# A change to a kernel

A Trainium2 kernel in raw Bass for eight cores. Each change is traced through the code before it is run; then its result is given, and at the end why.

## The inputs

From the reference program:

~~~python
D_MODEL = 1024
BATCH = 1
SEQ = 1024
DEPTH = 1
CTX_LEN = 256
GRID_W = 64
POOL_WIDTH = D_MODEL
POOL_GROUPS = 4
POOL_GROUP_DIM = POOL_WIDTH // POOL_GROUPS
POOL_WINDOWS = (2, 4, 8, 16)
N_HEADS = 16
QK_NOPE = 128
QK_ROPE = 64
V_DIM = 128
Q_LORA = 256
KV_LORA = 128
MLA_WIDTH = N_HEADS * V_DIM
ROPE_THETA = 10000.0
Q_BLOCK = 128
NORM_EPS = 1e-6
IN_SPLITS = (POOL_WIDTH, POOL_WIDTH, Q_LORA, KV_LORA + QK_ROPE, MLA_WIDTH, D_MODEL, D_MODEL)
IN_WIDTH = sum(IN_SPLITS)
kernel_name = "hybrid_pool_mla_prefix_dit_block"
_drawn_inputs = setup_inputs
def setup_inputs(seed: int = 0) -> dict:
    key = jax.random.key(seed)
    ks = jax.random.split(key, 20)
    f32 = jnp.float32
    n = lambda k, shape, s: jax.random.normal(k, shape, f32) * s
    return {
        "x": n(ks[0], (BATCH, SEQ, D_MODEL), 1.0),
        "c": n(ks[1], (BATCH, D_MODEL), 1.0),
        "ctx": n(ks[2], (BATCH, CTX_LEN, D_MODEL), 1.0),
        "c_ctx": n(ks[3], (D_MODEL,), 1.0),
        "ada_w": n(ks[4], (DEPTH, D_MODEL, 3 * D_MODEL), D_MODEL ** -0.5),
        "ada_b": n(ks[5], (DEPTH, 3 * D_MODEL), 0.02),
        "norm_g": 1.0 + n(ks[6], (DEPTH, D_MODEL), 0.05),
        "w_in": n(ks[7], (DEPTH, D_MODEL, IN_WIDTH), D_MODEL ** -0.5),
        "b_gate": n(ks[8], (DEPTH, 2 * D_MODEL), 0.02),
        "w_pool": n(ks[9], (DEPTH, POOL_GROUPS, POOL_GROUP_DIM, POOL_GROUP_DIM), POOL_GROUP_DIM ** -0.5),
        "pool_scale": 1.0 + n(ks[10], (DEPTH, POOL_WIDTH), 0.1),
        "q_norm_g": 1.0 + n(ks[11], (DEPTH, Q_LORA), 0.05),
        "w_qb": n(ks[12], (DEPTH, Q_LORA, N_HEADS * (QK_NOPE + QK_ROPE)), Q_LORA ** -0.5),
        "kv_norm_g": 1.0 + n(ks[13], (DEPTH, KV_LORA), 0.05),
        "w_kvb": n(ks[14], (DEPTH, KV_LORA, N_HEADS * (QK_NOPE + V_DIM)), KV_LORA ** -0.5),
        "w_proj_pool": n(ks[15], (DEPTH, POOL_WIDTH, D_MODEL), POOL_WIDTH ** -0.5),
        "w_proj_mla": n(ks[16], (DEPTH, MLA_WIDTH, D_MODEL), MLA_WIDTH ** -0.5),
        "w_out": n(ks[17], (DEPTH, D_MODEL, D_MODEL), D_MODEL ** -0.5),
        "final_g": 1.0 + n(ks[18], (D_MODEL,), 0.05),
    }
def setup_inputs(seed=0):
    import zlib
    import numpy as np
    out = dict(_drawn_inputs(seed))
    spreads = {}
    factors = {'ctx': 8.0,
     'ada_b': 4.093,
     'norm_g': 2.679,
     'b_gate': 8.0,
     'q_norm_g': 8.0,
     'kv_norm_g': 8.0}
    for name, (base, spread) in spreads.items():
        noise = np.random.default_rng([zlib.crc32(name.encode()), seed]).standard_normal(out[name].shape)
        drawn = base * np.exp(spread * noise) if base else spread * noise
        out[name] = __import__('jax').numpy.asarray(drawn.astype(out[name].dtype))
    for name, factor in factors.items():
        out[name] = (out[name] * factor).astype(out[name].dtype)
    return out
~~~

## The kernel

This version passes the check below. Parts that the changes do not touch are left out, as marked.

~~~python
from contextlib import ExitStack
import numpy as np
import concourse.bass as bass
from concourse import mybir
F32 = mybir.dt.float32
F32R = mybir.dt.float32r
BF16 = mybir.dt.bfloat16
ACT = mybir.ActivationFunctionType
ALU = mybir.AluOpType
AX_X = mybir.AxisListType.X
CORES = 8
P = 128
D = 1024
KT = D // P
# ... lines 15 to 18 left out
NKT = XT + CT
# ... lines 20 to 26 left out
ROPE = 64
RH = ROPE // 2
VD = 128
QL = 256
QLT = QL // P
KVL = 128
KVW = KVL + ROPE
# ... lines 34 to 36 left out
HALO = max(WINDOWS) // 2
LO_ROWS = 32
HALO_ROWS = 2 * LO_ROWS
QKT = KT // 4
# ... lines 41 to 45 left out
O_GM = O_KV + KVW
# ... lines 47 to 59 left out
STEP_UNITS = [[("gm", 0)], [("mix", 0), ("gp", 0)], [("gp", 1)], [("gm", 1)], [("pp", 0)], [("pp", 1)],
              [("mp", 0)], [("pm", 0), ("pm", 1)], [("gm", 2)], [("mp", 1)], [("gm", 3)], [("pm", 2)], [("pm", 3)],
              [], [("mm", 0)], [("pm", 4), ("gate", 0), ("pm", 5), ("gate", 1)]]
TAIL_UNITS = [("mm", 1), ("pm", 6), ("pm", 7), ("wo", 0)]
HALVED = ("mm", 0)
UNIT_PIECES = {"gm": 2, "gp": 2, "mp": 2, "mm": 2, "pp": 2, "pm": 1, "mix": 1, "wo": 4, "gate": 0}
RAW_KINDS = ("scale", "shift", "x", "qn", "qr", "kb", "mix", "gate")
# ... lines 67 to 74 stand in the diff
    for units in STEP_UNITS + [TAIL_UNITS]:
        for kind, n in units:
            pieces += [(kind, n * UNIT_PIECES[kind] + j) for j in range(UNIT_PIECES[kind])]
            if (kind, n) in GATE_AFTER:
                pieces.append(("gate", GATE_AFTER[kind, n]))
    return pieces
PIECES = stream_order()
# ... lines 82 to 88 stand in the diff
HALF_AT = {p: n for n, p in enumerate(HALVES)}
def unit_pieces(unit):
    kind, n = unit
    return [(kind, n * UNIT_PIECES[kind] + j) for j in range(UNIT_PIECES[kind])]
def step_pieces(h):
    units = STEP_UNITS[h] if h < HEADS else TAIL_UNITS if h == HEADS else []
    pieces = [p for u in units for p in unit_pieces(u) if p in SPLIT_AT]
# ... lines 96 to 100 left out
POOL_LOW = {("qa", 0), ("u", 0), ("u", 1), ("u", 2)}
# ... lines 102 to 113 left out
def w_uses():
    uses = [("kv", t) for t in range(NKT - 1)] + [("qa", 0), ("kv", NKT - 1)]
# ... lines 116 to 142 left out
T_USES += [("qn", n) for n in range(HEADS // 4)] + [("q2", n) for n in range(HEADS // 4)]
T_AT = {u: n for n, u in enumerate(T_USES)}
T_PT = len(T_USES)
T_ELSEWHERE = [T_AT["win", n] for n in (2, 3)]
PT_CHUNKS = ((0, 4), (4, 8), (8, NKT))
LATENT_CHUNKS = PT_CHUNKS
# ... lines 149 to 155 stand in the diff
ROW_AT = {r: n for n, r in enumerate(ROWS)}
TANH = [u for u in W_USES if u[0] in ("gm", "gp", "mp", "mm")]
TANH_AT = {u: n for n, u in enumerate(TANH)}
TURNED = [u for u in W_USES if u[0] in ("zT", "zpT", "yT")]
TURNED_AT = {u: n for n, u in enumerate(TURNED)}
TURNED_KINDS = ("zT", "zpT", "yT")
# ... lines 162 to 174 left out
def build_program(nc, k):
    with ExitStack() as ctx:
# ... lines 177 to 190 left out
        gain = sb("gain", [P, KT, 2])
        ssq = sb("ssq", [P, NKT + 1])
        rms = sb("rms", [P, NKT + 1])
        rstd = sb("rstd", [P, NKT + 1])
# ... lines 195 to 215 left out
        with ExitStack() as place:
            hT = sb("hT", [P, KT, P], place=place)
        row = sb("row", [P, 2, BANK])
        with ExitStack() as place:
            wc = sb("wc", [P, KT, 2, KVW], F32R, place)
# ... lines 221 to 231 left out
        with ExitStack() as place:
            wkv = sb("wkv", [P, KT, KVW], place=place)
            kv = sb("kv", [P, NKT, KVW], place=place)
# ... lines 235 to 239 left out
        with ExitStack() as place:
            xr = sb("xr", [P, D], place=place)
            xh = sb("xh", [P, D], place=place)
        hTH = sb("hTH", [P, KT, P], F32R)
        hTL = sb("hTL", [P, KT, P], F32R)
        with ExitStack() as early:
            with ExitStack() as place:
                wx = sb("wx", [P, KT, 2, KVW], F32R, place)
# ... lines 248 to 252 left out
            sb("wx_place", [P, 2 * KT * KVW], place=early)
            with ExitStack() as place:
                wg = sb("wg", [P, KT, KVW], place=place)
# ... lines 256 to 260 left out
            xhH = sb("xhH", [P, D], F32R, early)
            win = sb("win", [P, 2, GROUPS * P], F32R, early)
            with ExitStack() as place:
                kvb = sb("kvb", [P, 2, KVW], place=place)
            qr = sb("qr", [P, HEADS, ROPE], place=early)
            qnT = sb("qnT", [P, QLT, P], place=early)
            with ExitStack() as place:
                junk = sb("junk", [P, D], BF16, place)
                qn = sb("qn", [P, QL], place=place)
                kvrow = sb("kvrow", [P, KVW], place=place)
# ... lines 271 to 322 left out
        dve_step = sem("dve_step")
# ... lines 324 to 333 left out
        wg_rdy = sem("wg_rdy")
        wgH_rdy = sem("wgH_rdy")
        wgL_rdy = sem("wgL_rdy")
        ssq_rdy = sem("ssq_rdy")
        rms_rdy = sem("rms_rdy")
# ... lines 339 to 341 left out
        xhL_rdy = sem("xhL_rdy")
# ... lines 343 to 352 left out
        hTH_rdy = sem("hTH_rdy")
        hTL_rdy = sem("hTL_rdy")
# ... lines 355 to 403 left out
        def wait_used(eng, p):
            kind, j = p
            if kind in ("scale", "shift"):
                eng.wait_ge(rows_ps, j + 1 + 4 * (kind == "shift"))
            elif kind == "qn":
                eng.wait_ge(t_ps, T_AT["qn", 2 * j + 1] + 1)
# ... lines 410 to 415 left out
            else:
                last = {"qr": 1, "mix": 1}.get(kind, j if kind in ("u", "qa", "pm") else j // 2)
# ... lines 418 to 436 left out
        def t_freed(n):
            return n + 1 - sum(1 for u in T_USES[:n + 1] if u[0] == "qn")
# ... lines 439 to 443 left out
        def turned_rows(m):
            place = (psO[:], psW[0][:], psW[1][:], s_bank(2))[m] if m < 4 else psO[:]
            return place[:, 0:2 * QKT]
# ... lines 447 to 452 left out
        def low_part(engine, p, parts=1):
            engine.wait_ge(hi_rdy, SPLIT_AT[p] + 1)
            step = PW // parts
            for c in range(0, PW, step):
                cols = slice(c, c + step)
                last = engine.tensor_tensor(lo(p)[:, cols], raw(p)[:, cols], hi(p)[:, cols].bitcast(F32), ALU.subtract)
            return last
        def l_dve_count(u):
            return min(u + 1, L_KR) + max(0, u + 1 - L_Q)
        @block.sync
        def _(sp):
            def piece(p):
                i = AT[p]
                if i >= NR:
# ... lines 467 to 473 stand in the diff
                        sp.wait_ge(gate_used, 2 * (j + 1))
                    else:
                        wait_used(sp, old)
                source = k.xk[p[1]] if p[0] == "x" else k.stream[STREAM_AT[p]]
                sp.dma_start(raw(p), source).then_inc(raw_in[i % NR], 16)
            def row_of(r):
                n = ROW_AT[r]
                if n == 0:
                    sp.wait_ge(hTL_rdy, 1)
                if n >= 2:
                    sp.wait_ge(w_free, W_AT[ROWS[n - 2]] + 1)
                sp.dma_start(row[:, n % 2, :], k.rows[n:n + 1, :].to_broadcast([P, BANK])).then_inc(row_in[n % 2], 16)
            sp.dma_start(vt[:], k.vt).then_inc(vt_in, 16)
            for p in PIECES:
# ... lines 488 to 494 stand in the diff
                    sp.dma_start(cinv[:], k.cinv).then_inc(tab_in, 16)
                if p == ("gm", 2):
                    sp.wait_ge(l_ps, L_END)
                    sp.dma_start(wv[:], k.wv).then_inc(wv_in, 16)
                if p == ("mix", 0):
                    row_of(("mix", 0))
# ... lines 501 to 503 left out
                if p == ("gate", 3):
                    wait_used(sp, ("pp", 3))
                    sp.dma_start(gate[:], k.gate_b.to_broadcast([P, D])).then_inc(gate_in, 16)
                piece(p)
            sp.wait_ge(pv_ps, PAIRS)
            sp.dma_start(xo[:], k.xk[0][:, 0:D]).then_inc(end_in, 16)
            sp.dma_start(fg[:], k.final_g.to_broadcast([P, D])).then_inc(end_in, 16)
            for c, half_rdy in enumerate((out0_rdy, out1_rdy)):
                sp.wait_ge(half_rdy, 1)
                cc = slice(c * BANK, (c + 1) * BANK)
                sp.dma_start(k.out[:, cc], resg[:, cc]).then_inc(out_done, 16)
            sp.wait_ge(out_done, 32)
        @block.gpsimd
        def _(pool):
            def low(p):
                if p in SPLIT_AT and lo_on_pool(p):
                    low_part(nc.gpsimd, p, POOL_PARTS).then_inc(lo_pool, 1)
            nc.gpsimd.memset(ones[:], 1.0).then_inc(ones_rdy, 1)
# ... lines 522 to 527 stand in the diff
            low(("qa", 0))
            low(("u", 0))
            low(("u", 1))
            pool.wait_ge(ctokH_rdy, 1)
            for t in range(0, NKT, 2):
                last = nc.gpsimd.tensor_tensor(ctokL[:, t:t + 2, :], cn[:, t:t + 2, :],
                                               ctokH[:, t:t + 2, :].bitcast(F32), ALU.subtract)
# ... lines 535 to 537 left out
            nc.gpsimd.tensor_tensor(q2[:, 0:half, 1, :], qr[:, 0:half, :], q2[:, 0:half, 0, :].bitcast(F32),
                                    ALU.subtract).then_inc(q2L_rdy, 1)
# ... lines 540 to 544 left out
        def _(act):
            settle = Settled(act, act_step)
            def copy(out, x, scale=1.0):
                return nc.scalar.activation(out, x, ACT.Copy, scale=scale)
            def high(p):
# ... lines 550 to 553 left out
                copy(hi(p), raw(p)).then_inc(hi_rdy, 1)
            def ada_rows(m):
                act.wait_ge(rows_ps, m + 1)
                j = m % 4
                if m == 4:
                    act.wait_ge(ada_ps, 4)
                copy(ada_row[:, j * GD:(j + 1) * GD], s_bank(j % 2 if m < 4 else 2)[:, 0:GD]).then_inc(rows_rdy, 1)
            def turned_x(n):
                act.wait_ge(t_ps, n + 1)
                if n >= XB:
                    act.wait_ge(w_ps, (n - XB) // 2 + 1)
                copy(xTH[:, n % XB, :], psT[n % 2][:]).then_inc(t_hi, 1)
            def windowed(pair):
                for n in range(4 * pair, 4 * pair + 4):
# ... lines 568 to 573 left out
                    for kt in (n % 4 * 2, n % 4 * 2 + 1):
                        nc.scalar.activation(gtH[:, :, kt, :], window_sums(n, kt), ACT.Identity, scale=gain[:, kt, 0:1]
                                             ).then_inc(gtH_rdy, 1)
            def latents_out(u):
                act.wait_ge(l_ps, u + 1)
                t0, t1 = LATENT_CHUNKS[u]
                copy(cTH[:, t0 * P:t1 * P], s_bank(u % 3)[:, 0:(t1 - t0) * P]).then_inc(l_act, 1)
            act.wait_ge(vt_in, 16)
            nc.scalar.activation(th_c[:].rearrange("p a j -> p j a"),
                                 vt[:, V_C:V_C + 2 * KT].rearrange("p (j a) -> p j a", j=2), ACT.Tanh, scale=0.5
# ... lines 584 to 586 left out
            ada_rows(0)
            for j in range(4):
                if j < 3:
                    ada_rows(j + 1)
                else:
                    turned_x(0)
                    turned_x(1)
                act.wait_ge(wg_rdy, j + 1)
                q = slice(j * QKT, (j + 1) * QKT)
                copy(wx[:, q, 0, :], wg[:, q, :]).then_inc(wgH_rdy, 1)
            def square(t):
                rows = P
                if t < NKT:
                    wait_raw(act, ("x", t // 2))
                    src = x_tile(t)
                else:
# ... lines 603 to 609 stand in the diff
                                     ).then_inc(ssq_rdy, 1)
            def root(t0, n, done):
                act.wait_ge(ssq_rdy, done)
                rows = P if t0 < NKT else HALO_ROWS
                nc.scalar.activation(rms[0:rows, t0:t0 + n], ssq[0:rows, t0:t0 + n], ACT.Sqrt, scale=1.0 / D,
                                     bias=eps[0:rows, 0:1]).then_inc(rms_rdy, 1)
            turned_x(2)
# ... lines 617 to 643 stand in the diff
            act.wait_ge(hT_rdy, 1)
            copy(hTH[:], hT[:]).then_inc(hTH_rdy, 1)
            high(("u", 0))
            act.wait_ge(kvb_ps, 1)
            copy(kvrow[0:2, :], psO[0:2, 0:KVW]).then_inc(kvrow_rdy, 1)
            act.wait_ge(w_ps, W_AT["qa", 0] + 1)
            settle(nc.scalar.activation(junk[:, 0:QL], bank(("qa", 0))[:, 0:QL], ACT.Square, accum_out=qss[:, 0:1]))
            nc.scalar.activation(qss[:, 1:2], qss[:, 0:1], ACT.Sqrt, scale=1.0 / QL, bias=eps[:, 0:1]
# ... lines 652 to 654 left out
            def query(n):
                act.wait_ge(t_ps, T_AT["qn", n] + 1)
                copy(qnope[:, 4 * n:4 * n + 4, :], psT[T_AT["qn", n] % 2][:].rearrange("p (a n) -> p a n", n=P)
# ... lines 658 to 663 left out
            nc.scalar.activation(lrms[:], lss[:], ACT.Sqrt, scale=1.0 / KVL, bias=eps[:, 0:1]).then_inc(lrms_rdy, 1)
            act.wait_ge(cn_rdy, 1)
            copy(ctokH[:], cn[:]).then_inc(ctokH_rdy, 1)
# ... lines 667 to 671 left out
            copy(krH[:], kr[:].unsqueeze(2).to_broadcast([P, NKT, 2, ROPE])).then_inc(krH_rdy, 1)
            high(("u", 2))
            for u in range(L_KR, L_Q):
                act.wait_ge(l_ps, u + 1)
                t0, b = 2 * (u - L_KR), s_bank(u % 3)
                copy(k2H[:, t0 * P:(t0 + 2) * P], b[:, 0:2 * P])
                copy(k2L[:, t0 * P:(t0 + 2) * P], b[:, 2 * P:4 * P]).then_inc(l_act, 1)
            for n in range(HEADS // 4):
                if n == 1:
                    act.wait_ge(qr_rdy, 2)
                    copy(q2[:, :, 0, :], qr[:]).then_inc(q2H_rdy, 1)
                u = L_Q + n
                act.wait_ge(l_ps, u + 1)
                nc.scalar.activation(qtH[:, 4 * n:4 * n + 4, :], s_bank(u % 3).rearrange("p (a n) -> p a n", a=4),
                                     ACT.Identity, scale=vt[:, V_KG:V_KG + 1]).then_inc(l_act, 1)
# ... lines 687 to 697 left out
            def turned_weights(h, c):
# ... lines 699 to 703 left out
                copy(ptH[:, t0:t1, (h % 2) * P:(h % 2 + 1) * P],
                     psT[(T_PT + n) % 2][:, 0:(t1 - t0) * P].rearrange("p (a n) -> p a n", n=P)).then_inc(t_hi, 1)
            def latent_out(pair):
# ... lines 707 to 709 left out
                nc.scalar.activation(olat[:], psO[:, 0:2 * P], ACT.Identity, scale=kgh[:, 0:1]).then_inc(olat_rdy, 1)
            def turned(use):
                act.wait_ge(w_ps, W_AT[use] + 1)
                copy(turned_tiles(use)[0], bank(use)[:].rearrange("p (a n) -> p a n", n=P)).then_inc(turnedH, 1)
            def tanh_of(use):
# ... lines 715 to 723 left out
                nc.scalar.activation(dst, src, ACT.Tanh, scale=0.5).then_inc(th_rdy, 1)
# ... lines 725 to 774 left out
            nc.scalar.activation(frms[:, 1:2], frms[:, 0:1], ACT.Sqrt, scale=1.0 / D, bias=eps[:, 0:1]
                                 ).then_inc(frms_rdy, 1)
            act.wait_ge(frms_rdy, 3)
            nc.scalar.activation(resg[:, BANK:D], resg[:, BANK:D], ACT.Identity, scale=frms[:, 2:3]
                                 ).then_inc(out1_rdy, 1)
        @block.vector
        def _(dve):
            settle = Settled(dve, dve_step)
            tt, stt, ts = nc.vector.tensor_tensor, nc.vector.scalar_tensor_tensor, nc.vector.tensor_scalar
            def sub_hi(out, x, h):
                return tt(out, x, h.bitcast(F32), ALU.subtract)
# ... lines 786 to 789 left out
            settle(nc.vector.memset(cond32[:], 0.0))
            dve.wait_ge(vt_in, 16)
            ts(qgs[:], vt[:, V_QG:V_QG + QLT], SCALE, None, ALU.mult)
            ts(kgh[:], vt[:, V_KG:V_KG + 1], 0.5, None, ALU.mult)
            dve.wait_ge(th_c_rdy, 1)
            stt(out=cond[:].rearrange("p a j -> p j a"), in0=th_c[:].rearrange("p a j -> p j a"), scalar=1.0,
                in1=vt[:, V_C:V_C + 2 * KT].rearrange("p (j a) -> p j a", j=2), op0=ALU.add, op1=ALU.mult
# ... lines 797 to 802 left out
            def turned_x(n):
                dve.wait_ge(t_hi, n + 1)
                sub_hi(xTL[:, n % XB, :], psT[n % 2][:], xTH[:, n % XB, :]).then_inc(t_free, 1)
            def modulation(m):
                dve.wait_ge(ada_ps, m + 1)
                q = slice(m % 4 * QKT, (m % 4 + 1) * QKT)
                bias = (V_SC if m < 4 else V_SH) + m % 4 * QKT
                out = (mod_scale if m < 4 else mod_shift)[:, q, :]
                parts = turned_rows(m).rearrange("p (a j) -> p a j", j=2)
                step = stt(out=out, in0=parts, scalar=0.5,
                           in1=vt[:, bias:bias + QKT].unsqueeze(2).to_broadcast([P, QKT, 2]), op0=ALU.mult,
# ... lines 814 to 817 left out
                settle(step)
                ng = V_NG + m * QKT
                stt(out=gain[:, q, :], in0=out, scalar=1.0,
                    in1=vt[:, ng:ng + QKT].unsqueeze(2).to_broadcast([P, QKT, 2]), op0=ALU.add, op1=ALU.mult
                    ).then_inc(scale_rdy, 1)
                dve.wait_ge(scale_rdy, m + 1)
# ... lines 824 to 837 stand in the diff
                    turned_x(1)
                modulation(j)
                gained_weights(j)
                gained_low(j)
            def latents_of(t):
                dve.wait_ge(w_ps, W_AT["kv", t] + 1)
                ps = bank(("kv", t))
                settle(ts(kv[:, t, :], ps[:, 0:KVW], rstd[:, t:t + 1], None, ALU.mult))
                stt(out=kv[:, t, :], in0=ps[:, KVW:2 * KVW], scalar=rstd[:, t:t + 1], in1=kv[:, t, :], op0=ALU.mult,
                    op1=ALU.add).then_inc(w_free, 1)
            def windowed(pair):
                for n in range(4 * pair, 4 * pair + 4):
                    dve.wait_ge(gtH_rdy, 2 * n + 2)
                    for kt in (n % 4 * 2, n % 4 * 2 + 1):
                        last = stt(out=gtL[:, :, kt, :], in0=window_sums(n, kt), scalar=gain[:, kt, 0:1],
                                   in1=gtH[:, :, kt, :].bitcast(F32), op0=ALU.mult, op1=ALU.subtract)
                    last.then_inc(win_free if pair else t_free, 1)
            def own_tokens(j):
                dve.wait_ge(shift_rdy, j + 1)
                for kt in range(j * QKT, (j + 1) * QKT):
                    last = ts(hT[:, kt, :], psS[:, kt * P:(kt + 1) * P], gain[:, kt, 0:1], mod_shift[:, kt, 0:1],
                              ALU.mult, ALU.add)
                if j == 3:
                    last.then_inc(hT_rdy, 1)
# ... lines 862 to 869 stand in the diff
            ts(xr[:], x_tile(0), rstd[:, 0:1], None, ALU.mult).then_inc(xr_rdy, 1)
# ... lines 871 to 909 stand in the diff
            ts(qn[:], bank(("qa", 0))[:, 0:QL], qss[:, 2:3], None, ALU.mult).then_inc(w_free, 1)
            dve.wait_ge(kvb_ps, 2)
            settle(nc.vector.tensor_copy(kvb[:].rearrange("p a n -> p (a n)"), s_bank(2)[:, 0:2 * KVW]))
            latents_of(NKT - 1)
            dve.wait_ge(w_ps, W_AT["qnT", 0] + 1)
            for i in range(QLT):
                last = ts(qnT[:, i, :], bank(("qnT", 0))[:, i * P:(i + 1) * P], qgs[:, i:i + 1], None, ALU.mult)
# ... lines 917 to 919 left out
            tt(kv[:, 0:XT, :], kv[:, 0:XT, :], kvb[:, 0:1, :].to_broadcast([P, XT, KVW]), ALU.add)
            tt(kv[:, XT:, :], kv[:, XT:, :], kvb[:, 1:2, :].to_broadcast([P, CT, KVW]), ALU.add).then_inc(kv_rdy, 1)
            def branch_in(g):
                dve.wait_ge(w_ps, W_AT["u", g] + 1)
                ts(pooled[:, g * GD:(g + 1) * GD], bank(("u", g))[:, 0:GD], cinv[:, g:g + 1], None, ALU.mult
# ... lines 925 to 929 left out
            settle(nc.vector.reciprocal(lrstd[:], lrms[:]))
            tt(cn[:], kv[:, :, 0:KVL], lrstd[:].unsqueeze(2).to_broadcast([P, NKT, KVL]), ALU.mult).then_inc(cn_rdy, 1)
            dve.wait_ge(tab_in, 32)
            branch_in(0)
            first, second = kv[:, 0:XT, KVL:KVL + RH], kv[:, 0:XT, KVL + RH:KVW]
            tt(rtmp[:, 0], first, kcs[:, 0], ALU.mult)
            tt(rtmp[:, 1], second, kcs[:, 1], ALU.mult)
            tt(rtmp[:, 2], second, kcs[:, 0], ALU.mult)
            settle(tt(rtmp[:, 3], first, kcs[:, 1], ALU.mult))
            tt(kr[:, 0:XT, 0:RH], rtmp[:, 0], rtmp[:, 1], ALU.subtract)
            tt(kr[:, 0:XT, RH:ROPE], rtmp[:, 2], rtmp[:, 3], ALU.add)
            nc.vector.tensor_copy(kr[:, XT:, :], kv[:, XT:, KVL:KVW]).then_inc(kr_rdy, 1)
            for u in range(L_KR):
                dve.wait_ge(l_act, u + 1)
                t0, t1 = LATENT_CHUNKS[u]
                sub_hi(cTL[:, t0 * P:t1 * P], s_bank(u % 3)[:, 0:(t1 - t0) * P], cTH[:, t0 * P:t1 * P]
# ... lines 946 to 948 left out
            tt(krL[:], kr[:].unsqueeze(2).to_broadcast([P, NKT, 2, ROPE]), krH[:].bitcast(F32), ALU.subtract
               ).then_inc(krL_rdy, 1)
            def rotate(c):
# ... lines 952 to 955 left out
                cos, sin = (kcs[:, i, 0:1, :].to_broadcast([P, 8, RH]) for i in range(2))
                tt(rtmp[:, 0], ps[:, :, 0], cos, ALU.mult)
                tt(rtmp[:, 1], ps[:, :, 1], sin, ALU.mult)
                tt(rtmp[:, 2], ps[:, :, 1], cos, ALU.mult)
                tt(rtmp[:, 3], ps[:, :, 0], sin, ALU.mult).then_inc(w_free, 1)
                dve.wait_ge(w_free, W_AT["qr", c] + 1)
                h8 = slice(8 * c, 8 * c + 8)
                tt(qr[:, h8, 0:RH], rtmp[:, 0], rtmp[:, 1], ALU.subtract)
                tt(qr[:, h8, RH:ROPE], rtmp[:, 2], rtmp[:, 3], ALU.add).then_inc(qr_rdy, 1)
# ... lines 965 to 967 left out
            def query_low(n):
                dve.wait_ge(l_act, L_Q + n + 1)
                stt(out=qtL[:, 4 * n:4 * n + 4, :], in0=s_bank((L_Q + n) % 3).rearrange("p (a n) -> p a n", a=4),
                    scalar=vt[:, V_KG:V_KG + 1], in1=qtH[:, 4 * n:4 * n + 4, :].bitcast(F32), op0=ALU.mult,
                    op1=ALU.subtract).then_inc(l_dve, 1)
# ... lines 973 to 979 left out
            sub_hi(q2[:, half:, 1, :], qr[:, half:, :], q2[:, half:, 0, :]).then_inc(q2L_rdy, 1)
# ... lines 981 to 998 left out
            def turned_weights(h, c):
# ... lines 1000 to 1002 left out
                cols = slice((h % 2) * P, (h % 2 + 1) * P)
                sub_hi(ptL[:, t0:t1, cols], psT[(T_PT + n) % 2][:, 0:(t1 - t0) * P].rearrange(
# ... lines 1005 to 1009 left out
            def evacuate(use):
                kind, n = use
                ps = bank(use)
                cc = slice(n % 2 * BANK, (n % 2 + 1) * BANK)
                if kind not in TURNED_KINDS:
                    dve.wait_ge(w_ps, W_AT[use] + 1)
                if kind == "o":
                    dve.wait_ge(e_rdy, 2 * n + 2)
                    settle(nc.vector.reciprocal(rinv[:, 2 * n:2 * n + 2], sums[:, 2 * n:2 * n + 2]))
                    for j in range(2):
                        h = 2 * n + j
                        s = slice(h % HG * P, (h % HG + 1) * P)
                        last = stt(out=z[:, s], in0=ps[:, j * P:(j + 1) * P], scalar=rinv[:, h:h + 1],
                                   in1=sg[:, h // HG % 2, s], op0=ALU.mult, op1=ALU.mult)
                    last.then_inc(w_free, 1)
                elif kind in TURNED_KINDS:
                    dve.wait_ge(turnedH, TURNED_AT[use] + 1)
                    H, L = turned_tiles(use)
                    sub_hi(L, ps[:].rearrange("p (a n) -> p a n", n=P), H).then_inc(w_free, 1)
# ... lines 1029 to 1031 left out
                elif kind == "mix":
                    r = wait_row(use)
                    tt(pooled[:, cc], ps[:], r, ALU.mult).then_inc(w_free, 1)
                elif kind == "gm":
                    dve.wait_ge(th_rdy, TANH_AT[use] + 1)
                    stt(out=sg[:, n % 2, :], in0=th[:], scalar=1.0, in1=ps[:], op0=ALU.add, op1=ALU.mult
                        ).then_inc(w_free, 1)
                elif kind == "gp":
                    dve.wait_ge(th_rdy, TANH_AT[use] + 1)
                    stt(out=th[:], in0=th[:], scalar=1.0, in1=ps[:], op0=ALU.add, op1=ALU.mult).then_inc(w_free, 1)
                    dve.wait_ge(w_free, W_AT[use] + 1)
                    stt(out=pooled[:, cc], in0=th[:], scalar=0.5, in1=pooled[:, cc], op0=ALU.mult, op1=ALU.mult
# ... lines 1044 to 1046 left out
                elif kind in ("mp", "mm"):
                    r = wait_row(use)
                    wait_th(dve, TANH_AT[use])
                    tt(th[:], ps[:], r, ALU.add).then_inc(w_free, 1)
                elif kind == "pm":
                    if n < 2:
                        nc.vector.tensor_copy(ymla[:, cc], ps[:]).then_inc(w_free, 1)
                    else:
                        tt(ymla[:, cc], ymla[:, cc], ps[:], ALU.add).then_inc(w_free, 1)
                elif kind == "gate":
                    if n == 0:
                        dve.wait_ge(gate_in, 16)
                    stt(out=gate[:, cc], in0=ps[:], scalar=0.5, in1=gate[:, cc], op0=ALU.mult, op1=ALU.add
                        ).then_inc(w_free, 1)
            def gate_sum(j):
                wait_raw(dve, ("gate", j))
                for a in range(2):
                    w, c = raw(("gate", j))[:, a * D:(a + 1) * D], cond[:, 2 * j + a, 0:1]
                    if j == 0 and a == 0:
                        wait_used(dve, ("pp", 3))
                        ts(gacc[:], w, c, None, ALU.mult).then_inc(gate_used, 1)
                        continue
                    dve.wait_ge(gate_used, 2 * j + a)
                    stt(out=gacc[:], in0=w, scalar=c, in1=gacc[:], op0=ALU.mult, op1=ALU.add).then_inc(gate_used, 1)
            def gated_pool(c):
                dve.wait_ge(th_rdy, TANH_AT["mp", c] + 1)
                cc = slice(c * BANK, (c + 1) * BANK)
                stt(out=ypool[:, cc], in0=th[:], scalar=1.0, in1=ypool[:, cc], op0=ALU.add, op1=ALU.mult
                    ).then_inc(mp_rdy, 1)
            for h in range(HEADS):
# ... lines 1077 to 1091 left out
                if h in GATE_STEPS:
                    gate_sum(GATE_STEPS.index(h))
# ... lines 1094 to 1100 left out
            def merged_base(c):
                cc = slice(c * BANK, (c + 1) * BANK)
                dve.wait_ge(th_rdy, TANH_AT["mm", c] + 1)
                settle(stt(out=ymla[:, cc], in0=mmt[:, cc], scalar=1.0, in1=ymla[:, cc], op0=ALU.add, op1=ALU.mult))
                tt(ypool[:, cc], ypool[:, cc], ymla[:, cc], ALU.add).then_inc(base_rdy, 1)
            def merged(c):
                cc, use = slice(c * BANK, (c + 1) * BANK), ("pm", 6 + c)
                dve.wait_ge(base_rdy, c + 1)
                dve.wait_ge(w_ps, W_AT[use] + 1)
                stt(out=ymla[:, cc], in0=mmt[:, cc], scalar=1.0, in1=bank(use)[:], op0=ALU.add, op1=ALU.mult
                    ).then_inc(w_free, 1)
                dve.wait_ge(w_free, W_AT[use] + 1)
                tt(ymla[:, cc], ymla[:, cc], ypool[:, cc], ALU.add).then_inc(y_rdy, 1)
# ... lines 1114 to 1126 left out
            for i, (c0, c1) in enumerate(END_PARTS):
                cc = slice(c0, c1)
                dve.wait_ge(r_ps, i + 1)
                settle(stt(out=res[:, cc], in0=end_bank(i), scalar=0.5, in1=gate[:, cc], op0=ALU.mult, op1=ALU.mult))
                tt(res[:, cc], res[:, cc], xo[:, cc], ALU.add).then_inc(res_rdy, 1)
                dve.wait_ge(res_rdy, i + 1)
                settle(tt(resg[:, cc], res[:, cc], fg[:, cc], ALU.mult))
# ... lines 1134 to 1138 left out
            ts(resg[:, 0:BANK], resg[:, 0:BANK], frms[:, 2:3], None, ALU.mult).then_inc(out0_rdy, 1)
        @block.tensor
        def _(pe):
# ... lines 1142 to 1149 left out
            def t_bank(n):
                if n >= 2:
                    old = n - 4 if n - 2 in T_ELSEWHERE else n - 2
                    if old < T_PT and T_USES[old][0] == "qn":
# ... lines 1154 to 1162 left out
            def turn_rows(m):
                pe.wait_ge(rows_rdy, m + 1)
                if m == 0:
                    pe.wait_ge(pick_rdy, 1)
                if m > 4:
                    pe.wait_ge(shift_rdy, m - 4)
                for i in range(QKT):
                    o = m % 4 * QKT + i
                    last = mm(turned_rows(m)[:, 2 * i:2 * (i + 1)], ada_row[:, o * P:(o + 1) * P], pick[:], start=True,
                              stop=True)
                last.then_inc(ada_ps, 1)
            def ada(m):
                p = ("scale" if m < 4 else "shift", m % 4)
                wait_raw(pe, p)
                if m == 0:
                    pe.wait_ge(cond32_rdy, 1)
                if m in (2, 3) or m > 4:
                    pe.wait_ge(rows_rdy, m - 1 if m < 4 else m)
                ps = s_bank(m % 2 if m < 4 else 2)
                for kt in range(KT):
                    q = slice(kt % QUADS * QUAD, (kt % QUADS + 1) * QUAD)
                    last = mm(ps[q, 0:GD], cond32[:, kt, :], raw(p)[:, kt * GD:(kt + 1) * GD], start=(kt < QUADS),
                              stop=(kt >= KT - QUADS))
                last.then_inc(rows_ps, 1)
                if 0 < m < 4:
                    turn_rows(m - 1)
            def warm(n):
                for _ in range(n):
                    mm(psT[1][:, 0:P], ones[:].to_broadcast([P, P]), ones[:].to_broadcast([P, P]), start=True,
# ... lines 1192 to 1194 left out
            for m in range(4):
                ada(m)
                warm(WARM_BETWEEN[m])
            def latents_of(t):
                if t:
                    pe.wait_ge(wgL_rdy, 4 if t < XT else 8)
                pe.wait_ge(t_free, 2 * t + 2)
                w = wx if t < XT else wc
                ps = w_bank(("kv", t))
                for kt in range(KT):
                    if t == 0 and kt % QKT == 0:
                        pe.wait_ge(wgL_rdy, kt // QKT + 1)
                    b, f = (2 * t + kt // 4) % XB, slice(kt % 4 * P, (kt % 4 + 1) * P)
                    mm(ps[:, 0:2 * KVW], xTH[:, b, f], w[:, kt].rearrange("p a n -> p (a n)"), start=(kt == 0),
                       stop=False)
                    last = mm(ps[:, 0:KVW], xTL[:, b, f], w[:, kt, 0, :], start=False, stop=(kt == KT - 1))
                last.then_inc(w_ps, 1)
# ... lines 1212 to 1216 left out
                        kt = 4 * half + f
                        last = turn(ps[:, f * P:(f + 1) * P], x_tile(t)[:, kt * P:(kt + 1) * P])
                    last.then_inc(t_ps, 1)
            pe.wait_ge(const_in, 16)
            turn_tokens(0)
            turn_rows(3)
# ... lines 1223 to 1238 stand in the diff
                if n in (0, 1):
                    t_bank(T_AT["win", n])
                if n == 4:
                    pe.wait_ge(w_free, W_AT["qr", 1] + 1)
                if n in (6, 7):
                    pe.wait_ge(t_free, t_freed(T_AT["q2", n - 4]))
                ps = window_bank(n)
                for i in range(2):
                    kt = n % 4 * 2 + i
                    c, q = slice(kt * P, (kt + 1) * P), slice(2 * pair * P, 2 * (pair + 1) * P)
# ... lines 1249 to 1251 left out
                    last = mm(out, xhH[:, c], win[:, 1, q], start=False, stop=True)
                last.then_inc(win_ps if pair else t_ps, 1)
            def branch_in(g):
# ... lines 1255 to 1261 left out
                for kt in range(KT):
                    w = slice(kt * GD, (kt + 1) * GD)
# ... lines 1264 to 1267 left out
            for kt in range(KT):
                last = mm(psO[0:2, 0:KVW], mod_shift[:, kt, :], wkv[:, kt, :], start=(kt == 0), stop=(kt == KT - 1))
            last.then_inc(kvb_ps, 1)
            p = ("qa", 0)
            wait_lo(pe, p)
            pe.wait_ge(hTL_rdy, 1)
            ps = w_bank(p)
            for kt in range(KT):
                w = slice(kt * QL, (kt + 1) * QL)
                last = mm3(nc, ps[:, 0:QL], hTH[:, kt, :], hTL[:, kt, :], hi(p)[:, w], lo(p)[:, w], kt == 0,
# ... lines 1278 to 1280 left out
            for j in range(2):
                last = mm(s_bank(2)[:, j * KVW:(j + 1) * KVW], ident[0:2, j:j + 1].to_broadcast([2, P]),
                          kvrow[0:2, :], start=True, stop=True)
            last.then_inc(kvb_ps, 1)
            latents_of(NKT - 1)
            ps = w_bank(("qnT", 0))
            pe.wait_ge(w_free, W_AT["qa", 0] + 1)
            for i in range(QLT):
                last = turn(ps[:, i * P:(i + 1) * P], qn[:, i * P:(i + 1) * P])
            last.then_inc(w_ps, 1)
            pe.wait_ge(xrL_rdy, 1)
            pe.wait_ge(xhL_rdy, 1)
# ... lines 1293 to 1305 left out
            for n in range(HEADS // 4):
                p = ("qn", n // 2)
                wait_raw(pe, p)
                ps = t_bank(T_AT["qn", n])
# ... lines 1310 to 1357 left out
            def scores(h):
# ... lines 1359 to 1364 left out
                for c0, c1 in S_CHUNKS:
                    out, c = psS[:, c0:c1], slice(c0, c1)
# ... lines 1367 to 1407 left out
            def project(use, H, L, tiles=range(KT)):
                kind, n = use
                ps = w_bank(use)
                for kt in tiles:
# ... lines 1412 to 1415 left out
                    w = slice(f * BANK, (f + 1) * BANK)
# ... lines 1417 to 1419 left out
            def project_group(use, heads=range(HG)):
# ... lines 1421 to 1424 left out
                for f in heads:
                    w = slice(f * BANK, (f + 1) * BANK)
# ... lines 1427 to 1429 left out
            def work(use):
# ... lines 1431 to 1445 left out
                elif kind == "mix":
# ... lines 1447 to 1450 left out
                    for g in (2 * n, 2 * n + 1):
                        for a in range(2):
                            w = slice((2 * g + a) * GD, (2 * g + a + 1) * GD)
# ... lines 1454 to 1456 left out
                elif kind == "gate":
# ... lines 1458 to 1460 left out
                    mm(ps[:], ones[:].to_broadcast([P, P]), gacc[:, n * BANK:(n + 1) * BANK], start=True,
# ... lines 1462 to 1467 left out
                else:
                    project(use, hTH, hTL, range(4, KT) if use == HALVED else range(KT))
            for h in range(HEADS):
# ... lines 1471 to 1478 left out
                if h + 1 < HEADS and HALVED in STEP_UNITS[h + 1]:
                    project(HALVED, hTH, hTL, range(4))
# ... lines 1481 to 1483 left out
            project(("mm", 1), hTH, hTL, range(0, 2))
            turn_weights(HEADS - 1, (2,))
            project(("mm", 1), hTH, hTL, range(2, 4))
            values(PAIRS - 1)
            project(("mm", 1), hTH, hTL, range(4, 5))
            work(("o", PAIRS - 1))
            project(("mm", 1), hTH, hTL, range(5, 6))
            work(("zT", HEADS // HG - 1))
            project(("mm", 1), hTH, hTL, range(6, KT))
# ... lines 1493 to 1496 left out
            for a in range(2):
                pe.wait_ge(w_free, W_AT["yT", a] + 1)
                for c in range(2):
                    p = ("wo", 2 * a + c)
                    wait_lo(pe, p)
                    for i, (c0, c1) in enumerate(END_PARTS):
                        if c0 // BANK != c:
                            continue
                        for f in range(4):
                            kt, w = 4 * a + f, slice(f * BANK + c0 - c * BANK, f * BANK + c1 - c * BANK)
# ... lines 1507 to 1524 left out
def windows(core):
    own = np.arange(core * P, (core + 1) * P)
    halo = np.concatenate([own[0] - HALO + np.arange(HALO), own[-1] + 1 + np.arange(HALO)])
    win = np.zeros((P, 2, GROUPS, P), np.float32)
    inv = np.zeros((P, GROUPS), np.float32)
    for g, w in enumerate(WINDOWS):
# ... lines 1531 to 1533 left out
        edge = (halo[:, None] >= a) & (halo[:, None] < b)
        win[0:2 * HALO, 1, g] = edge
        win[LO_ROWS:LO_ROWS + 2 * HALO, 1, g] = edge
# ... lines 1537 to 1541 left out
def kernel(x, c, ctx, c_ctx, ada_w, ada_b, norm_g, w_in, b_gate, w_pool, pool_scale, q_norm_g, w_qb,
# ... lines 1543 to 1556 left out
    w_kv = np.concatenate([w_in[:, O_KV:O_KV + KVL], w_in[:, O_KV + KVL:O_KV + KVW][:, rot]], axis=1)
    def piece(p):
        kind, j = p
        if kind in ("scale", "shift"):
            return feature_tiles(ada_w, 0, KT, {"shift": 0, "scale": D}[kind] + j * GD, GD)
# ... lines 1562 to 1565 left out
        if kind == "qa":
            return feature_tiles(w_in, 0, KT, O_QA, QL)
        if kind == "qn":
# ... lines 1569 to 1587 left out
    shared = {
        "stream": np.stack([piece(p) for p in STREAMED]),
        "vt": np.concatenate(vectors).reshape(V_END, P).T, "ident": np.eye(P, dtype=np.float32),
        "wkv": feature_tiles(w_kv, 0, KT, 0, KVW).reshape(P, KT, KVW),
        "wv": heads_kv[:, :, NOPE:],
        "rows": np.concatenate([scale_rows, b_gate.reshape(4, BANK)]),
# ... lines 1594 to 1596 left out
    for core in range(CORES):
        order = [(core + i) % XT for i in range(XT)]
        tiles = [x[t * P:(t + 1) * P] for t in order] + [ctx[t * P:(t + 1) * P] for t in range(CT)]
        xh = np.zeros((HALO_ROWS, D), np.float32)
        for r in (0, LO_ROWS):
            for i in range(HALO):
                before, after = core * P - HALO + i, (core + 1) * P + i
                if before >= 0:
                    xh[r + i] = x[before]
                if after < SEQ:
                    xh[r + HALO + i] = x[after]
        win, cinv = windows(core)
        kcs = np.stack([np.stack([table[t * P:(t + 1) * P] for t in order], axis=1) for table in (cos, sin)], axis=1)
        own = {"xk": np.stack(tiles).reshape(NKT // 2, 2, P, D).transpose(0, 2, 1, 3).reshape(NKT // 2, P, 2 * D),
               "xh": xh, "win": win, "cinv": cinv, "kcs": kcs}
# ... lines 1612 to 1620 left out
~~~

## The check

Each version is built for the chip and then run in the instruction-level simulator with its race detector on. The run must end, and the outputs must be finite and agree with the reference within bounds. A version can fail by a data race, a semaphore race, a deadlock, NaN or inf, wrong values, a read of memory that it has not written, or a refusal by the build. The simulator fills memory that was never written with NaN and refuses most reads of bytes that still belong to an earlier tile. The race detector takes semaphore waits and drains, with what follows from them, as order. Queue order serves between TensorE's matmuls and transposes, except in the row-tile case below; on another engine it does not order a compute instruction's write after an earlier compute instruction's read, whatever the distance. It also counts as data races, when nothing orders them, two engines on one PSUM bank and 32-partition quadrant, reads included; two matmuls from different row tiles of one tiling mode into one bank and quadrant; and two Pool instructions in which different Q7 cores both read or both write the same 16 partitions, the cores being counted from each operand's start partition. A wait on an engine's compute instruction covers its earlier compute instructions. Most reads of SBUF or PSUM bytes last written under another tensor's name are refused, padding included.

## Change 1, to the kernel above

~~~diff
--- before.py
+++ after.py
@@ -67,8 +67,8 @@
 GATE_AFTER = {("gm", 3): 0, ("pm", 2): 1, ("pm", 3): 2, ("mm", 0): 3}
 GATE_STEPS = (11, 12, 13, 14)
 LATE_STEP = 12
-FIRST_PIECES = [("scale", 0), ("scale", 1), ("scale", 2), ("scale", 3), ("x", 0), ("shift", 0), ("x", 1), ("x", 2),
-                ("shift", 1), ("shift", 2), ("x", 3), ("shift", 3), ("x", 4), ("qa", 0), ("u", 0), ("qn", 0),
+FIRST_PIECES = [("scale", 0), ("scale", 1), ("scale", 2), ("scale", 3), ("x", 0), ("shift", 0), ("x", 1), ("shift", 1),
+                ("x", 2), ("shift", 2), ("x", 3), ("shift", 3), ("x", 4), ("qa", 0), ("u", 0), ("qn", 0),
                 ("qn", 1), ("qr", 0), ("u", 1), ("kb", 0), ("u", 2), ("u", 3)]
 def stream_order():
     pieces = list(FIRST_PIECES)
@@ -82,7 +82,6 @@
 AT = {p: i for i, p in enumerate(PIECES)}
 SPLIT = [p for p in PIECES if p[0] not in RAW_KINDS]
 SPLIT_AT = {p: j for j, p in enumerate(SPLIT)}
-CTX_WEIGHTS = (3, 4, 5, 6)
 HIGH_AFTER = {8: [("qa", 0)]}
 HALVES = [p for p in PIECES if p[0] in ("gm", "gp", "mp", "mm", "pp", "wo") and p[1] % UNIT_PIECES[p[0]] < (
     2 if p[0] == "wo" else 1)]
@@ -149,7 +148,8 @@
 L_KR = len(LATENT_CHUNKS)
 L_Q = L_KR + NKT // 2
 L_END = L_Q + HEADS // 4
-SHIFT_AFTER = (4, 6, 7, 8)
+SHIFT_AT = (2, 4, 6, 8)
+HALO_AT = 7
 END_PARTS = ((0, BANK), (BANK, BANK + BANK // 2), (BANK + BANK // 2, D))
 S_CHUNKS = ((0, 512), (512, 1024), (1024, KEYS))
 ROWS = [("mix", 0), ("mix", 1), ("mp", 0), ("mp", 1), ("mm", 0), ("mm", 1)]
@@ -467,7 +467,7 @@
                     kind, j = old = PIECES[i - NR]
                     if kind == "x":
                         sp.wait_ge(t_ps, 4 * (j + 1))
-                        sp.wait_ge(ssq_rdy, 2 * (j + 1) + (j > 0))
+                        sp.wait_ge(ssq_rdy, 2 * (j + 1) + (2 * j > HALO_AT))
                         if j == 0:
                             sp.wait_ge(xr_rdy, 1)
                     elif kind == "gate":
@@ -488,7 +488,7 @@
                 if p == ("scale", 2):
                     sp.dma_start(ident[:], k.ident).then_inc(const_in, 16)
                     sp.dma_start(wkv[:], k.wkv).then_inc(kv_in, 16)
-                if p == ("x", 2):
+                if p == ("shift", 3):
                     sp.dma_start(xh[0:HALO_ROWS, :], k.xh).then_inc(halo_in, 16)
                 if p == ("qr", 0):
                     sp.dma_start(kcs[:], k.kcs).then_inc(tab_in, 16)
@@ -522,6 +522,16 @@
             pool.wait_ge(ones_rdy, 1)
             nc.gpsimd.memset(xhH[HALO_ROWS:P, :].bitcast(F32), 0.0).then_inc(xh_zero, 1)
             pool.wait_ge(xh_zero, 1)
+            pool.wait_ge(wgL_rdy, 4)
+            for j in range(4):
+                q = slice(j * QKT, (j + 1) * QKT)
+                nc.gpsimd.tensor_tensor(wg[:, q, :], wkv[:, q, :], gain[:, q, 1:2].to_broadcast([P, QKT, KVW]),
+                                        ALU.mult).then_inc(wg_rdy, 1)
+                pool.wait_ge(wg_rdy, 5 + j)
+                nc.gpsimd.tensor_copy(wc[:, q, 0, :], wg[:, q, :]).then_inc(wgH_rdy, 1)
+                pool.wait_ge(wgH_rdy, 5 + j)
+                nc.gpsimd.tensor_tensor(wc[:, q, 1, :], wg[:, q, :], wc[:, q, 0, :].bitcast(F32), ALU.subtract
+                                        ).then_inc(wgL_rdy, 1)
             pool.wait_ge(xrH_rdy, 1)
             pool.dma_start(win[:], k.win).then_inc(win_in, 16)
             nc.gpsimd.tensor_tensor(xrL[:], xr[:], xrH[:].bitcast(F32), ALU.subtract).then_inc(xrL_rdy, 1)
@@ -603,7 +613,7 @@
                     act.wait_ge(halo_in, 16)
                     rows = HALO_ROWS
                     src = xh[0:rows, :]
-                n = t + (t > 1) if t < NKT else 2
+                n = t + (t > HALO_AT) if t < NKT else HALO_AT + 1
                 if n:
                     act.wait_ge(ssq_rdy, n)
                 nc.scalar.activation(junk[0:rows, :], src, ACT.Square, accum_out=ssq[0:rows, t:t + 1]
@@ -617,27 +627,18 @@
             turned_x(3)
             square(0)
             square(1)
-            turned_x(4)
-            turned_x(5)
             root(0, 2, 2)
-            turned_x(6)
-            turned_x(7)
-            square(NKT)
-            root(NKT, 1, 3)
             for t in range(2, NKT):
-                if t > 3:
-                    turned_x(2 * t)
-                    turned_x(2 * t + 1)
-                if t in CTX_WEIGHTS:
-                    j = CTX_WEIGHTS.index(t)
-                    act.wait_ge(wg_rdy, 5 + j)
-                    q = slice(j * QKT, (j + 1) * QKT)
-                    copy(wc[:, q, 0, :], wg[:, q, :]).then_inc(wgH_rdy, 1)
+                if t in SHIFT_AT:
+                    ada_rows(4 + SHIFT_AT.index(t))
+                turned_x(2 * t)
+                turned_x(2 * t + 1)
                 square(t)
                 if t % 2:
-                    root(t - 1, 2, t + 2)
-                if t in SHIFT_AFTER:
-                    ada_rows(4 + SHIFT_AFTER.index(t))
+                    root(t - 1, 2, t + 1 + (t > HALO_AT))
+                if t == HALO_AT:
+                    square(NKT)
+                    root(NKT, 1, t + 2)
                 for p in HIGH_AFTER.get(t, ()):
                     high(p)
             act.wait_ge(xrL_rdy, 1)
@@ -824,14 +825,13 @@
             def gained_weights(m):
                 if m == 0:
                     dve.wait_ge(kv_in, 16)
-                j, q = m // 4, slice(m % 4 * QKT, (m % 4 + 1) * QKT)
-                tt(wg[:, q, :], wkv[:, q, :], gain[:, q, j:j + 1].to_broadcast([P, QKT, KVW]), ALU.mult
+                q = slice(m * QKT, (m + 1) * QKT)
+                tt(wg[:, q, :], wkv[:, q, :], gain[:, q, 0:1].to_broadcast([P, QKT, KVW]), ALU.mult
                    ).then_inc(wg_rdy, 1)
             def gained_low(m):
-                q = slice(m % 4 * QKT, (m % 4 + 1) * QKT)
+                q = slice(m * QKT, (m + 1) * QKT)
                 dve.wait_ge(wgH_rdy, m + 1)
-                w = wx if m < 4 else wc
-                sub_hi(w[:, q, 1, :], wg[:, q, :], w[:, q, 0, :]).then_inc(wgL_rdy, 1)
+                sub_hi(wx[:, q, 1, :], wg[:, q, :], wx[:, q, 0, :]).then_inc(wgL_rdy, 1)
             for j in range(4):
                 if j == 3:
                     turned_x(0)
@@ -862,8 +862,8 @@
             def inverse_rms(t0, n):
                 rows = P if t0 < NKT else HALO_ROWS
                 settle(nc.vector.reciprocal(rstd[0:rows, t0:t0 + n], rms[0:rows, t0:t0 + n]))
-            for n in range(2, 6):
-                turned_x(n)
+            turned_x(2)
+            turned_x(3)
             dve.wait_ge(rms_rdy, 1)
             inverse_rms(0, 2)
             latents_of(0)
@@ -871,39 +871,33 @@
             dve.wait_ge(xr_rdy, 1)
             nc.vector.tensor_copy(xrH[:], xr[:]).then_inc(xrH_rdy, 1)
             for t in range(2, NKT):
-                if t - 1 in SHIFT_AFTER:
-                    j = SHIFT_AFTER.index(t - 1)
+                if t > 2:
+                    if t % 2 == 0:
+                        dve.wait_ge(rms_rdy, t // 2)
+                        inverse_rms(t - 2, 2)
+                    latents_of(t - 2)
+                turned_x(2 * t)
+                turned_x(2 * t + 1)
+                if t - 1 in SHIFT_AT:
+                    j = SHIFT_AT.index(t - 1)
                     modulation(4 + j)
                     if j == 0:
                         dve.wait_ge(hT_ps, 1)
                     own_tokens(j)
-                if t in CTX_WEIGHTS:
-                    gained_weights(4 + CTX_WEIGHTS.index(t))
-                if t > 2:
-                    turned_x(2 * t)
-                    turned_x(2 * t + 1)
-                if t in CTX_WEIGHTS:
-                    gained_low(4 + CTX_WEIGHTS.index(t))
-                if t == 7:
+                if t == HALO_AT + 1:
                     rows = slice(0, HALO_ROWS)
-                    dve.wait_ge(rms_rdy, 2)
+                    dve.wait_ge(rms_rdy, NKT // 2)
                     inverse_rms(NKT, 1)
                     settle(ts(xh[rows, :], xh[rows, :], rstd[rows, NKT:NKT + 1], None, ALU.mult))
                     settle(nc.vector.tensor_copy(xhH[rows, :], xh[rows, :]))
                     r = slice(LO_ROWS, HALO_ROWS)
                     sub_hi(xhH[r, :], xh[r, :], xhH[r, :]).then_inc(xhL_rdy, 1)
-                if t == 2:
-                    continue
-                if t % 2 == 0:
-                    dve.wait_ge(rms_rdy, t // 2 + 1)
-                    inverse_rms(t - 2, 2)
-                latents_of(t - 2)
                 for p in HIGH_AFTER.get(t, ()):
                     low(p)
+            dve.wait_ge(hTH_rdy, 1)
+            sub_hi(hTL[:], hT[:], hTH[:]).then_inc(hTL_rdy, 1)
             dve.wait_ge(rms_rdy, NKT // 2 + 1)
             inverse_rms(NKT - 2, 2)
-            dve.wait_ge(hTH_rdy, 1)
-            sub_hi(hTL[:], hT[:], hTH[:]).then_inc(hTL_rdy, 1)
             latents_of(NKT - 2)
             dve.wait_ge(qrms_rdy, 1)
             settle(nc.vector.reciprocal(qss[:, 2:3], qss[:, 1:2]))
@@ -1223,16 +1217,16 @@
             turn_tokens(1)
             for t in range(2, NKT):
                 latents_of(t - 2)
-                if t - 1 in SHIFT_AFTER:
-                    turn_rows(4 + SHIFT_AFTER.index(t - 1))
-                if t == 4:
+                if t in SHIFT_AT:
+                    ada(4 + SHIFT_AT.index(t))
+                if t - 1 in SHIFT_AT:
+                    turn_rows(4 + SHIFT_AT.index(t - 1))
+                if t == 3:
                     pe.wait_ge(xr_rdy, 1)
                     for kt in range(KT):
                         last = turn(psS[:, kt * P:(kt + 1) * P], xr[:, kt * P:(kt + 1) * P])
                     last.then_inc(hT_ps, 1)
                 turn_tokens(t)
-                if t in SHIFT_AFTER:
-                    ada(4 + SHIFT_AFTER.index(t))
             latents_of(NKT - 2)
             def windowed(n):
                 pair = n // 4
~~~

### Trace

1. The diff, in order.
- FIRST_PIECES: ("shift", 1) moves ahead of ("x", 2). It touches ring slots.
- CTX_WEIGHTS is removed. SHIFT_AFTER becomes SHIFT_AT = (2, 4, 6, 8), and HALO_AT = 7 is new.
- SP: a new ssq_rdy threshold for x pieces, and the xh DMA moves to ("shift", 3).
- Pool: twelve new instructions make wc from wkv and gain through wg, on wg_rdy, wgH_rdy and wgL_rdy.
- ACT: a new loop order, with the halo square and root after t = 7 and no wc copy.
- DVE: gained_* serve wx only, the loop is reordered, the halo is at t = 8, and hTL comes before the last inverse_rms.
- PE: ada at t in SHIFT_AT ahead of turn_tokens, and the hT turn at t = 3. It touches s_bank(2), psO and psS.

2. Can the shared counters wg_rdy, wgH_rdy and wgL_rdy be met by the wrong increments? DVE raises wg_rdy and wgL_rdy 1..4, and ACT raises wgH_rdy 1..4. Pool starts at `pool.wait_ge(wgL_rdy, 4)`, which follows gained_low(3), which waited for wgH_rdy 4, which ACT raised after its own wait for wg_rdy 4. So every wait at 4 or below is met before Pool adds anything. Pool then raises each to 5..8 in a chain: for j = 0, wg_rdy 5, then wgH_rdy 5, then wgL_rdy 5; for j = 3, all reach 8. PE waits for 4 when t < 8 and for 8 at t = 8 and 9. Only one increment meets each value.

3. Pool data. Pool overwrites wg quarter j, whose old readers were ACT's high copy and DVE's gained_low. Both are covered by wgL_rdy 4. gain[:, q, 1:2] comes from modulation(0..3) on DVE, which that wait also covers. wkv arrives on kv_in, which DVE waited for before gained_weights(0), so Pool has it through the chain. Within a turn, the wg read waits for wg_rdy 5 + j and the wc[:, q, 0] read waits for wgH_rdy 5 + j. The Trainium skill's GPSIMD page says that consecutive Pool instructions are no barrier across cores; here each dependent one waits, and all start at partition 0.

4. Are the operands legal? All are SBUF, and Pool touches no PSUM. Writing float32r from Pool's tensor_tensor already occurs for xrL. tensor_copy into an F32R output is the same form that DVE uses for xrH, and L is taken from what was actually stored, so the split remains consistent.

5. Which bytes reuse these places? xr and xh are released just before hTH and hTL are allocated, so hTH may cover xr and hTL may cover xh. ACT writes hTH after xrL_rdy (Pool's reading of xr done, and DVE's xrH copy before it) and hT_rdy (PE's turn of xr done through hT_ps). DVE writes hTL after hTH_rdy. The last xh read is the halo sub_hi at t = 8, and hT_rdy is raised at t = 9 by own_tokens(3), so ACT's wait for it, and then hTH_rdy, covers that read. row may cover hT, and SP still waits for hTL_rdy. What reuses wg and wc is in left-out lines, and so is its guard. The wg reads now end on Pool, which PE picks up at wgL_rdy 8 before latents_of(8). A user of those bytes ordered only behind DVE's step 6 would be exposed, but no printed line shows one.

6. ssq and rms counts, with NKT = 10. square(t) waits for n = t up to t = 7; square(NKT) waits for 8; square(8) waits for 9; square(9) waits for 10. The roots ask for 2 (tiles 0 and 1), 4, 6 and 8 (t = 3, 5, 7), then root(NKT) asks for t + 2 = 9, and at t = 9 for 11. rms_rdy therefore reads 1, 2, 3, 4, 5 (halo), 6. DVE waits for 1; for 2 at t = 4; 3 at t = 6; 4 at t = 8; 5 for the halo; and 6 at the end. Each matches. SP waits for 2, 4, 6, 8 for x 0..3, and for 11 for x 4, which matches too.

7. Trips of the loop. Before it, PE does turn_tokens(0), turn_rows(3), turn_tokens(1).
At t = 2 PE runs latents_of(0), ada(4), turn_tokens(2). ACT runs ada_rows(4) then turned_x(4), (5), in PE's order. DVE has done turned_x(2), (3) and latents_of(0), and then takes turned_x(4), (5).
At t = 3 PE runs latents_of(1) (t_free 4, given by turned_x(3)), turn_rows(4), the hT turn after xr_rdy, and turn_tokens(3). DVE runs latents_of(1), turned_x(6), (7), modulation(4), own_tokens(0). xr_rdy was raised before DVE's loop, so no cycle arises.
At t = 6 PE's ada(6) waits for rows_rdy 6, which ACT gave at t = 4.
At t = 9 PE's turn_rows(7) waits for shift_rdy 3, given by modulation(6) at DVE's t = 7. latents_of(7) needs only wgL_rdy 4.
ACT's high of ("qa", 0) at t = 8 keeps its place.

8. Does ada(4), which has no rows_rdy wait, meet DVE's read of s_bank(2) in modulation(3)? It now comes two trips earlier. latents_of(0) stands ahead of it on PE and waits at kt = 6 for wgL_rdy 4, raised by gained_low(3), which follows modulation(3). The collision closes there. ada(5..7) wait for ACT's rows_rdy 5..7. psO's turn_rows(5..7) wait for shift_rdy 1..3. The hT turn writes psS columns 0 to 1023, which are banks 0 and 1, last read by ada_rows(2) and (3); turn_rows(3) waited for rows_rdy 4. ada_row's chunk 0 is overwritten after ada_ps 4.

9. Ring order. Consumption is shift 0, x 1, shift 1, x 2, shift 2, x 3, shift 3, x 4, exactly the new stream order, so a small ring does not invert it. The host builds the stream from the same list. The xh DMA precedes the wait of ("shift", 3), whose predecessors are used by t = 7 at the latest, before or while ACT asks for halo_in after square(7). No tile behind it is needed for that, so no deadlock shows. The final order of hTL and inverse_rms(8, 2) is free: hTH_rdy needs only hT_rdy and xrL_rdy.

10. Weighing. No printed line yields a fault. The riskiest new access is Pool's rewriting of wg and its write of wc, closed by `pool.wait_ge(wgL_rdy, 4)` on the front side and PE's wait for 8 on the back. Next comes ada(4) into s_bank(2), closed by latents_of(0). What remains open is the unseen reuse of wg's bytes, where a race would be the failure. The forecast is a pass.

Verdict before the run: it passes the check (chance of passing: 77 in 100).

### Result

The version passed the check. It also gave the right result on a Trainium2 chip.

## Why change 1 passed

A near version failed with a data race:

~~~text
RaceCondition: Single-core race (core 0)
WRITE(xh) without proper synchronization with prior op READ(hTL) which is PE instruction #369, but this WRITE is only synchronized with PE instructions through #358.
Prior Instruction I-2027 :  PE Matmult out=[dt.float32@psW1_set:[[512, 128], [1, 256]]] in=[dt.float32r@whi_set:[[8192, 128], [1, 256]], dt.float32r@hTL_set:[[1024, 128], [1, 128]]] start_tensor_calc=False stop_tensor_calc=False tile_size=(128, 128) tile_position=(0, 0) 
[cut]
~~~

From that version to this one (the hunks that bear on the fault; 2 others are left out):

~~~diff
--- before.py
+++ after.py
@@ -150,4 +150,5 @@
 L_END = L_Q + HEADS // 4
 SHIFT_AT = (2, 4, 6, 8)
+HALO_AT = 7
 END_PARTS = ((0, BANK), (BANK, BANK + BANK // 2), (BANK + BANK // 2, D))
 S_CHUNKS = ((0, 512), (512, 1024), (1024, KEYS))
@@ -488,5 +489,5 @@
                     sp.dma_start(ident[:], k.ident).then_inc(const_in, 16)
                     sp.dma_start(wkv[:], k.wkv).then_inc(kv_in, 16)
-                if p == ("qa", 0):
+                if p == ("shift", 3):
                     sp.dma_start(xh[0:HALO_ROWS, :], k.xh).then_inc(halo_in, 16)
                 if p == ("qr", 0):
@@ -634,9 +636,10 @@
                 square(t)
                 if t % 2:
-                    root(t - 1, 2, t + 1)
+                    root(t - 1, 2, t + 1 + (t > HALO_AT))
+                if t == HALO_AT:
+                    square(NKT)
+                    root(NKT, 1, t + 2)
                 for p in HIGH_AFTER.get(t, ()):
                     high(p)
-            square(NKT)
-            root(NKT, 1, NKT + 1)
             act.wait_ge(xrL_rdy, 1)
             act.wait_ge(hT_rdy, 1)
@@ -882,20 +885,19 @@
                         dve.wait_ge(hT_ps, 1)
                     own_tokens(j)
+                if t == HALO_AT + 1:
+                    rows = slice(0, HALO_ROWS)
+                    dve.wait_ge(rms_rdy, NKT // 2)
+                    inverse_rms(NKT, 1)
+                    settle(ts(xh[rows, :], xh[rows, :], rstd[rows, NKT:NKT + 1], None, ALU.mult))
+                    settle(nc.vector.tensor_copy(xhH[rows, :], xh[rows, :]))
+                    r = slice(LO_ROWS, HALO_ROWS)
+                    sub_hi(xhH[r, :], xh[r, :], xhH[r, :]).then_inc(xhL_rdy, 1)
                 for p in HIGH_AFTER.get(t, ()):
                     low(p)
             dve.wait_ge(hTH_rdy, 1)
             sub_hi(hTL[:], hT[:], hTH[:]).then_inc(hTL_rdy, 1)
-            dve.wait_ge(rms_rdy, NKT // 2)
+            dve.wait_ge(rms_rdy, NKT // 2 + 1)
             inverse_rms(NKT - 2, 2)
             latents_of(NKT - 2)
-            def halo():
-                rows = slice(0, HALO_ROWS)
-                dve.wait_ge(rms_rdy, NKT // 2 + 1)
-                inverse_rms(NKT, 1)
-                settle(ts(xh[rows, :], xh[rows, :], rstd[rows, NKT:NKT + 1], None, ALU.mult))
-                settle(nc.vector.tensor_copy(xhH[rows, :], xh[rows, :]))
-                r = slice(LO_ROWS, HALO_ROWS)
-                sub_hi(xhH[r, :], xh[r, :], xhH[r, :]).then_inc(xhL_rdy, 1)
-            halo()
             dve.wait_ge(qrms_rdy, 1)
             settle(nc.vector.reciprocal(qss[:, 2:3], qss[:, 1:2]))
~~~

The place that could most easily break is the memory shared by the halo tile and `hTL`. `xr` and `xh` lie in a `place` that closes just before `hTH` and `hTL` are allocated, and each of the four takes 1024 fp32 per partition; the near message pairs `xh` with `hTL`.

Here every use of `xh` ends first. `if t == HALO_AT + 1:` puts the halo block at t = 8. `own_tokens(3)`, at t = 9, raises `hT_rdy`, ACT's `copy(hTH[:], hT[:])` waits for it, and `sub_hi(hTL[:], ...)` waits for `hTH_rdy`. ACT's own read of `xh`, `square(NKT)`, stands before that copy, and the DMA comes at `("shift", 3)`.

The near version defined `halo()` after that `sub_hi` and called it after `latents_of(NKT - 2)`. DVE thus wrote `hTL` over bytes still needed as `xh`, raised `hTL_rdy`, and PE could begin `("qa", 0)`. The halo's `settle(ts(xh[rows, :], ...))`, likely the WRITE named, then had no wait on that read: PE #369 reads `hTL`, while the write is ordered only through #358. The rule comes from the message and the check: a compute instruction's write needs a wait or an explicit drain that covers an earlier compute instruction's read of the same bytes, under whichever name.

The trace in hindsight. The forecast was right. Step 5 decided it: the last `xh` read at t = 8, then `hT_rdy` at t = 9, then `hTH_rdy`, before `hTL` is written. Recounted, steps 6 to 8 hold: ssq_rdy 2, 4, 6, 8, 9, 11; rms_rdy up to 6; `ada(4)` behind wgL_rdy 4.



Step 10 ranked Pool's writes of `wg` and `wc` and then `ada(4)` as riskiest, whereas the near run broke at the `xh`/`hTL` overlay. Step 5's open doubt, the unseen reuse of `wg`'s bytes, showed no race in this run. Step 9 rested on the unprinted ring size `NR`; no deadlock appeared.

To carry over. When a change moves the last use of a buffer whose place is given to a later tensor, check that each access of the old name comes before the first write of the new one, with waits that cover those accesses.
